# Attention phase: a shorter opening before the first head pair, with its remaining row maxima and transposes moved into that pair's own unit slots

A Trainium2 kernel in raw Bass, reviewed for correctness before it was run.

## The reference

~~~python
import jax, jax.numpy as jnp
from jax import lax
import numpy as np
D_MODEL = 1024
BATCH = 1
SEQ = 2048
DEPTH = 2
DEC_BATCH = 8
DEC_SEQ = 1
PAST_LEN = 512
PAGE_SIZE = 128
N_A = DEPTH // 2
N_B = DEPTH - N_A
H_A = 4
DK_A = D_MODEL // 2 // H_A
DV_A = D_MODEL // H_A
DK_TOT = H_A * DK_A
DV_TOT = H_A * DV_A
GATE_RANK = 16
GATE_TAU = 16.0
GLA_CHUNK = 64
GLA_IN = 2 * DK_TOT + 2 * DV_TOT + GATE_RANK
HD_B = 64
H_B = D_MODEL // HD_B
D_B = H_B * HD_B
KV_OUT = 2 * D_B + H_B
Q_BLOCK = 128
EPS = 1e-6
kernel_name = "yoco_gla_fox_decoder_step"
def rms_norm(x):
    xf = x.astype(jnp.float32)
    return (xf * lax.rsqrt(jnp.mean(xf * xf, axis=-1, keepdims=True) + EPS)).astype(x.dtype)
def ada_params(c, w, b, n):
    mod = jax.nn.silu(c) @ w + b
    return jnp.split(mod[:, None, :], n, axis=-1)
def gla_scan(q, k, v, loga, s0, chunk):
    f32 = jnp.float32
    B, L, H, DK = q.shape
    DV = v.shape[-1]
    n = L // chunk
    def to_chunks(t):
        return t.astype(f32).reshape(B, n, chunk, H, t.shape[-1]).transpose(1, 0, 3, 2, 4)
    qc, kc, vc, gc = to_chunks(q), to_chunks(k), to_chunks(v), to_chunks(loga)
    causal = jnp.tril(jnp.ones((chunk, chunk), dtype=bool))[None, None, :, :, None]
    def step(s, inp):
        qi, ki, vi, gi = inp
        b = jnp.cumsum(gi, axis=2)
        diff = jnp.where(causal, b[:, :, :, None, :] - b[:, :, None, :, :], -jnp.inf)
        att = jnp.einsum('bhik,bhjk,bhijk->bhij', qi, ki, jnp.exp(diff))
        o = jnp.einsum('bhij,bhjv->bhiv', att, vi) + jnp.einsum('bhik,bhkv->bhiv', qi * jnp.exp(b), s)
        b_last = b[:, :, -1:, :]
        s_new = jnp.exp(b_last[:, :, 0, :, None]) * s + jnp.einsum('bhjk,bhjv->bhkv', ki * jnp.exp(b_last - b), vi)
        return s_new, o
    s_fin, oc = lax.scan(step, s0.astype(f32), (qc, kc, vc, gc))
    o = oc.transpose(1, 0, 3, 2, 4).reshape(B, L, H, DV)
    return o, s_fin
def gla_mixer(h, s0, w_in, w_g2, b_g, onorm, w_out, chunk):
    B, L, _ = h.shape
    proj = h @ w_in
    q, k, v, g, z = jnp.split(proj, [DK_TOT, 2 * DK_TOT, 2 * DK_TOT + DV_TOT, 2 * DK_TOT + 2 * DV_TOT], axis=-1)
    q = q.reshape(B, L, H_A, DK_A) * (DK_A ** -0.5)
    k = k.reshape(B, L, H_A, DK_A)
    v = v.reshape(B, L, H_A, DV_A)
    loga = (jax.nn.log_sigmoid((z @ w_g2 + b_g).astype(jnp.float32)) / GATE_TAU).reshape(B, L, H_A, DK_A)
    o, s = gla_scan(q, k, v, loga, s0, chunk)
    o = rms_norm(o.astype(h.dtype)) * onorm
    o = o.reshape(B, L, DV_TOT) * jax.nn.silu(g)
    return o @ w_out, s
def fox_shared_kv(x, c, kv_ada_w, kv_ada_b, w_kv, b_f, k_norm):
    B, L, _ = x.shape
    shift, scale = ada_params(c, kv_ada_w, kv_ada_b, 2)
    u = rms_norm(x) * (1 + scale) + shift
    p = u @ w_kv
    k = rms_norm(p[..., :D_B].reshape(B, L, H_B, HD_B)) * k_norm
    v = p[..., D_B:2 * D_B].reshape(B, L, H_B, HD_B)
    logf = jax.nn.log_sigmoid((p[..., 2 * D_B:] + b_f).astype(jnp.float32))
    return k, v, logf
def fox_mixer(h, k_all, v_all, f_all, past, w_in, q_norm, w_out):
    B, L, _ = h.shape
    T = k_all.shape[1]
    proj = h @ w_in
    q = rms_norm(proj[..., :D_B].reshape(B, L, H_B, HD_B)) * q_norm * (HD_B ** -0.5)
    g = proj[..., D_B:]
    f_q = f_all[:, past:]
    f_k = f_all.transpose(0, 2, 1)
    qb = Q_BLOCK if L % Q_BLOCK == 0 else L
    nb = L // qb
    kpos = jnp.arange(T)
    def block(args):
        i, q_blk, fq_blk = args
        qpos = past + i * qb + jnp.arange(qb)
        s = jnp.einsum('bqhd,bkhd->bhqk', q_blk, k_all, preferred_element_type=jnp.float32)
        s = s + fq_blk.transpose(0, 2, 1)[..., None] - f_k[:, :, None, :]
        s = jnp.where((kpos[None, :] <= qpos[:, None])[None, None], s, -jnp.inf)
        p = jax.nn.softmax(s, axis=-1)
        return jnp.einsum('bhqk,bkhd->bqhd', p.astype(v_all.dtype), v_all)
    q_blocks = q.reshape(B, nb, qb, H_B, HD_B).swapaxes(0, 1)
    fq_blocks = f_q.reshape(B, nb, qb, H_B).swapaxes(0, 1)
    o = lax.map(block, (jnp.arange(nb), q_blocks, fq_blocks))
    o = o.swapaxes(0, 1).reshape(B, L, D_B)
    return (o * jax.nn.silu(g)) @ w_out
def trunk(x, c, s_gla, k_past, v_past, logf_past, gla_chunk, ada_w, ada_b, gla_w_in, gla_w_g2, gla_b_g,
          gla_onorm, gla_w_out, kv_ada_w, kv_ada_b, w_kv, b_f, k_norm, fox_w_in, q_norm, fox_w_out):
    past = k_past.shape[1]
    new_s = []
    for layer in range(DEPTH):
        if layer == N_A:
            k_new, v_new, logf_new = fox_shared_kv(x, c, kv_ada_w, kv_ada_b, w_kv, b_f, k_norm)
            k_all = jnp.concatenate([k_past.astype(k_new.dtype), k_new], axis=1)
            v_all = jnp.concatenate([v_past.astype(v_new.dtype), v_new], axis=1)
            f_all = jnp.cumsum(jnp.concatenate([logf_past.astype(jnp.float32), logf_new], axis=1), axis=1)
        shift, scale, gate = ada_params(c, ada_w[layer], ada_b[layer], 3)
        h = rms_norm(x) * (1 + scale) + shift
        if layer < N_A:
            out, s = gla_mixer(h, s_gla[layer], gla_w_in[layer], gla_w_g2[layer], gla_b_g[layer],
                               gla_onorm[layer], gla_w_out[layer], gla_chunk)
            new_s.append(s)
        else:
            j = layer - N_A
            out = fox_mixer(h, k_all, v_all, f_all, past, fox_w_in[j], q_norm[j], fox_w_out[j])
        x = x + gate * out
    return x, jnp.stack(new_s), k_new, v_new, logf_new
def setup_inputs(seed: int = 0) -> dict:
    key = jax.random.key(seed)
    ks = jax.random.split(key, 32)
    f32 = jnp.float32
    n_pages = PAST_LEN // PAGE_SIZE
    used = DEC_BATCH * n_pages
    n_pool = used + (used + 3) // 4
    nrm = lambda k, shape, s: jax.random.normal(k, shape, f32) * s
    page_table = jax.random.permutation(ks[0], n_pool)[:used].reshape(DEC_BATCH, n_pages).astype(jnp.int32)
    return {
        "x_prompt": nrm(ks[1], (BATCH, SEQ, D_MODEL), 1.0),
        "x_sample": nrm(ks[2], (DEC_BATCH, DEC_SEQ, D_MODEL), 1.0),
        "c_prompt": nrm(ks[3], (BATCH, D_MODEL), 1.0),
        "c_sample": nrm(ks[4], (DEC_BATCH, D_MODEL), 1.0),
        "state_gla": nrm(ks[5], (N_A, DEC_BATCH, H_A, DK_A, DV_A), 1.0),
        "cache_k": nrm(ks[6], (n_pool, PAGE_SIZE, H_B, HD_B), 1.0),
        "cache_v": nrm(ks[7], (n_pool, PAGE_SIZE, H_B, HD_B), 1.0),
        "cache_logf": jax.nn.log_sigmoid(3.5 + nrm(ks[8], (n_pool, PAGE_SIZE, H_B), 1.5)),
        "page_table": page_table,
        "ada_w": nrm(ks[9], (DEPTH, D_MODEL, 3 * D_MODEL), 0.5 * D_MODEL ** -0.5),
        "ada_b": nrm(ks[10], (DEPTH, 3 * D_MODEL), 0.02),
        "gla_w_in": nrm(ks[11], (N_A, D_MODEL, GLA_IN), D_MODEL ** -0.5),
        "gla_w_g2": nrm(ks[12], (N_A, GATE_RANK, DK_TOT), GATE_RANK ** -0.5),
        "gla_b_g": nrm(ks[13], (N_A, DK_TOT), 0.1),
        "gla_onorm": 1.0 + nrm(ks[14], (N_A, DV_A), 0.02),
        "gla_w_out": nrm(ks[15], (N_A, DV_TOT, D_MODEL), DV_TOT ** -0.5),
        "kv_ada_w": nrm(ks[16], (D_MODEL, 2 * D_MODEL), 0.5 * D_MODEL ** -0.5),
        "kv_ada_b": nrm(ks[17], (2 * D_MODEL,), 0.02),
        "w_kv": nrm(ks[18], (D_MODEL, KV_OUT), D_MODEL ** -0.5),
        "b_f": jax.random.uniform(ks[19], (H_B,), f32, 1.0, 6.0),
        "k_norm": 1.0 + nrm(ks[20], (HD_B,), 0.02),
        "fox_w_in": nrm(ks[21], (N_B, D_MODEL, 2 * D_B), D_MODEL ** -0.5),
        "q_norm": 1.0 + nrm(ks[22], (N_B, HD_B), 0.02),
        "fox_w_out": nrm(ks[23], (N_B, D_B, D_MODEL), D_B ** -0.5),
    }
def reference(x_prompt, x_sample, c_prompt, c_sample, state_gla, cache_k, cache_v, cache_logf, page_table,
              ada_w, ada_b, gla_w_in, gla_w_g2, gla_b_g, gla_onorm, gla_w_out, kv_ada_w, kv_ada_b, w_kv, b_f,
              k_norm, fox_w_in, q_norm, fox_w_out):
    bp = x_prompt.shape[0]
    bs = page_table.shape[0]
    s0 = jnp.zeros((N_A, bp, H_A, DK_A, DV_A), jnp.float32)
    k0 = jnp.zeros((bp, 0, H_B, HD_B), x_prompt.dtype)
    v0 = jnp.zeros((bp, 0, H_B, HD_B), x_prompt.dtype)
    lf0 = jnp.zeros((bp, 0, H_B), jnp.float32)
    y_prompt, s_p, k_p, v_p, lf_p = trunk(
        x_prompt, c_prompt, s0, k0, v0, lf0, GLA_CHUNK, ada_w, ada_b, gla_w_in, gla_w_g2, gla_b_g,
        gla_onorm, gla_w_out, kv_ada_w, kv_ada_b, w_kv, b_f, k_norm, fox_w_in, q_norm, fox_w_out)
    k_past = cache_k[page_table].reshape(bs, -1, H_B, HD_B)
    v_past = cache_v[page_table].reshape(bs, -1, H_B, HD_B)
    lf_past = cache_logf[page_table].reshape(bs, -1, H_B)
    y_sample, s_s, k_s, v_s, lf_s = trunk(
        x_sample, c_sample, state_gla, k_past, v_past, lf_past, 1, ada_w, ada_b, gla_w_in, gla_w_g2, gla_b_g,
        gla_onorm, gla_w_out, kv_ada_w, kv_ada_b, w_kv, b_f, k_norm, fox_w_in, q_norm, fox_w_out)
    return (y_prompt, y_sample, s_p, s_s, k_p, v_p, lf_p, k_s, v_s, lf_s)
_drawn_inputs = setup_inputs
def setup_inputs(seed=0):
    import zlib
    import numpy as np
    out = dict(_drawn_inputs(seed))
    spreads = {}
    factors = {'cache_logf': 3.871, 'gla_onorm': 8.0, 'k_norm': 2.93, 'q_norm': 8.0}
    for name, (base, spread) in spreads.items():
        noise = np.random.default_rng([zlib.crc32(name.encode()), seed]).standard_normal(out[name].shape)
        drawn = base * np.exp(spread * noise) if base else spread * noise
        out[name] = __import__('jax').numpy.asarray(drawn.astype(out[name].dtype))
    for name, factor in factors.items():
        out[name] = (out[name] * factor).astype(out[name].dtype)
    return out
~~~

## The kernel before

This version passed the check below.

Parts that the change does not touch are left out, as marked.

~~~python
from contextlib import ExitStack
import concourse.bass as bass
from concourse import mybir
P = 128
NB = 512
F32 = mybir.dt.float32
F32R = mybir.dt.float32r
BF16 = mybir.dt.bfloat16
I32 = mybir.dt.int32
ALU = mybir.AluOpType
ACT = mybir.ActivationFunctionType
AX = mybir.AxisListType
ds = bass.ds
EPS = 1e-6
GATE_TAU = 16.0
LINES = 4
HIDE = -1e30
class Names:
    pass
def col_blocks(w, j):
    return w.rearrange("(k p) n -> p k n", p=P)[:, :, ds(j * NB, NB)]
def make_constants(nc, g):
# ... lines 23 to 45 left out
def modulation_phase(nc, g):
    D, K, NC = g.D, g.K, g.NS + 1
    DEEP = 4
# ... lines 49 to 54 left out
    N = len(blocks)
    with ExitStack() as st:
        sb = lambda n, s, d=F32: st.enter_context(nc.sbuf_tensor(n, s, d))
# ... lines 58 to 74 left out
        TURNS = NB // P
        with nc.Block() as block:
            @block.sync
            def _(sp):
# ... lines 79 to 89 left out
                for w, b in sources:
                    n = b.shape[1]
                    sp.dma_start(bias[0:NC, at:at + n], b.broadcast_to([NC, n])).then_inc(bias_loaded, 16)
                    at += n
                for n in range(DEEP, N):
# ... lines 95 to 120 left out
            def _(pe):
# ... lines 122 to 128 left out
                def project(n):
# ... lines 130 to 136 left out
                    mm.then_inc(w_used, 1)
                def turn(n):
                    pe.wait_ge(parts_ready, n + 1)
                    if n >= 2:
# ... lines 141 to 186 left out
XS = 4
# ... lines 188 to 197 left out
STRIP, STRIPS = 32, 4
SAMPLE_AFTER = 2
# ... lines 200 to 215 left out
def projection_phase(nc, g, name, x_rows, x_sample, shift_block, scale_block, plan, loads=(), gate=None, turned_x=None, sums=False):
    D, K, T, NT, NS, NC = g.D, g.K, g.T, g.NT, g.NS, g.NS + 1
    HD = g.HD
    UB = NT + 1
    ROUNDS = NT // LINES
    NG = T // NB
# ... lines 222 to 229 left out
    R = NB // P
    with ExitStack() as st:
        sb = lambda n, s, d=F32: st.enter_context(nc.sbuf_tensor(f"{name}_{n}", s, d))
# ... lines 233 to 263 left out
        if sums:
            HB = g.HB
# ... lines 266 to 272 left out
            SUM_TILES, TOTALS, F_PARTS = {t: range(4 * t - 4, 4 * t) for t in range(1, 5)}, 6, {8 + G: G for G in range(NG)}
            assert NT == 16 and NG == 4
        if gate:
            z_cols = gate.w2.shape[0]
            GROUP = P // NG
# ... lines 278 to 298 left out
        if wide_logf:
            p_logf, HB = plan[-1], g.HB
            W = NT * HB
# ... lines 302 to 316 left out
        def w2_load(sp):
            for q in range(NG):
                for part_ in range(2):
                    at = q * GROUP + part_ * z_cols
                    sp.dma_start(w2[at:at + z_cols], gate.w2).then_inc(w2_loaded, 16)
        def piece_store(sp, i):
            sp.wait_ge(gate_done, i + 1)
# ... lines 324 to 437 left out
        def gates_values(dve):
# ... lines 439 to 452 left out
            dve.wait_ge(gates_chain, 3)
            dve.scalar_tensor_tensor(a_gates, x_gates, -1.0, x_gates, ALU.mult, ALU.max).then_inc(gates_chain, 1)
            dve.scalar_tensor_tensor(a_gates_s, x_gates_s, -1.0, x_gates_s, ALU.mult, ALU.max).then_inc(gates_chain, 1)
            dve.wait_ge(gates_ln, 2)
            dve.scalar_tensor_tensor(g.logf_all[:, 0:W], x_gates, 0.0, a_gates, ALU.min, ALU.subtract).then_inc(gates_made, 1)
# ... lines 458 to 482 left out
        def forget_sums(dve, t):
# ... lines 484 to 490 left out
            if t == TOTALS:
                dve.wait_ge(sums_made, NT)
                for a in range(2):
                    dve.tensor_copy(ends[:, a * NT // 2:(a + 1) * NT // 2], F[a][:, P - 1:T // 2:P]).then_inc(sums_made, 1)
                dve.wait_ge(sums_made, NT + 2)
                dve.tensor_tensor_scan(totals[:, :], one_row[:, 0:NT], ends[:, :], 0.0, ALU.mult, ALU.add).then_inc(sums_made, 1)
                dve.wait_ge(sums_made, NT + 3)
                for part_, before in ((F[0][:, P:], totals[:, 0:NT // 2 - 1]), (F[1], totals[:, NT // 2 - 1:NT - 1])):
# ... lines 499 to 501 left out
            if t in F_PARTS:
                G = F_PARTS[t]
# ... lines 504 to 511 left out
        def sums_store(sp, t):
# ... lines 513 to 516 left out
            if t in F_PARTS:
                G = F_PARTS[t]
# ... lines 519 to 923 left out
def gla_projections(nc, g):
    w = g.i.gla_w_in[0]
    with ExitStack() as st:
        b_g = st.enter_context(nc.sbuf_tensor("b_g", [P, g.HA], F32))
# ... lines 928 to 950 left out
def gla_phase(nc, g):
    D, K, NT, NS, HA, DV = g.D, g.K, g.NT, g.NS, g.HA, g.DV
    Q4, HALF = P // 4, P // 2
    NC = NS + 1
    with ExitStack() as st:
        sb = lambda n, s, d=F32: st.enter_context(nc.sbuf_tensor(f"gl_{n}", s, d))
# ... lines 957 to 971 left out
        S = sb("S", [P, HA, DV])
# ... lines 973 to 1014 left out
        FIRST = 2
# ... lines 1016 to 1024 left out
        with nc.Block() as block:
# ... lines 1026 to 1323 left out
            def _(dve):
                def prepare(c):
# ... lines 1326 to 1332 left out
                    dve.wait_ge(diff_chain, c + 1)
                    dve.tensor_scalar(d_own[:, :, :], d_own[:, :, :], 80.0 * GATE_TAU, -80.0 * GATE_TAU, ALU.min, ALU.max).then_inc(diff_done, 1)
                    difference(d_near, HALF, Q4 - 1).then_inc(diff_done, 1)
                    difference(d_far, P, HALF - 1).then_inc(diff_done, 1)
# ... lines 1337 to 1469 left out
def kv_projections(nc, g):
    with ExitStack() as st:
        norm = st.enter_context(nc.sbuf_tensor("k_norm_rows", [P, g.HD], F32))[:, :]
        bias = st.enter_context(nc.sbuf_tensor("b_f_rows", [P, g.HB], F32))[:, :]
# ... lines 1474 to 1484 left out
def fox_projections(nc, g):
    with ExitStack() as st:
        norm = st.enter_context(nc.sbuf_tensor("q_norm_rows", [P, g.HD], F32))[:, :]
# ... lines 1488 to 1493 left out
def attention_phase(nc, g):
    T, NT, HD, HB, NG = g.T, g.NT, g.HD, g.HB, g.T // NB
    R = NB // P
    exp_units = [(G, i) for G in range(NG) for i in range(R * G + R)]
    UN = len(exp_units)
    units_to = lambda G: R * (G + 1) * (G + 2) // 2
    PAIRS = HB // 2
    PG = g.PAGES
    assert PG == 4 and PAIRS == g.NS and PAIRS % 2 == 0
    OWN, NEXT, LAST, CARRIED = 0, 1, 2, 3
    maxima_of = lambda G: [("max", t, c) for t in range(R * G, R * G + R) for c in range(G + 1)]
    last_maxima = [("max", t, c) for c in range(NG) for t in range(T // P - R, T // P)]
    ahead = [f for G in range(NG - 1) for f in maxima_of(G)]
    AHEAD = len(ahead)
    max_slots = list(enumerate([(OWN, f) for f in last_maxima] + [(NEXT, f) for f in ahead]))
    turn_slots = {0: (CARRIED, "m_row", 2, 0), 2: (LAST, "sum", 3, 0), 3: (LAST, "pick", 3, 0), 4: (LAST, "spread", 3, 0),
                  6: (OWN, "sum", 0, 0), 7: (OWN, "pick", 0, 0), 8: (OWN, "spread", 0, 0),
                  9: (NEXT, "turn", 0, 0), 11: (NEXT, "turn", 0, 1), 13: (NEXT, "turn", 1, 0), 14: (OWN, "sum", 1, 0), 15: (OWN, "pick", 1, 0),
                  16: (OWN, "spread", 1, 0), 17: (OWN, "m_row", 3, 0), 18: (NEXT, "turn", 1, 1),
                  21: (NEXT, "turn", 2, 0), 23: (NEXT, "m_row", 0, 0), 25: (NEXT, "turn", 2, 1),
                  26: (OWN, "sum", 2, 0), 27: (OWN, "pick", 2, 0), 28: (OWN, "spread", 2, 0), 30: (NEXT, "m_row", 1, 0),
                  32: (NEXT, "turn", 3, 0), 35: (NEXT, "turn", 3, 1)}
    def slots_with(*whose):
        slots, n_turn = [[] for _ in range(UN)], 0
        for e, (who, (kind, a, b)) in max_slots:
            if who in whose:
                slots[e].append((who, kind, a, b, e + AHEAD - (UN if who == NEXT else 0)))
                if e + 1 == len(max_slots) or (a, b) in ((R * G + R - 1, G) for G in range(NG)):
                    slots[e].append((who, "m_max", a // R, 0, 0))
        for e in range(UN):
            if e in turn_slots and turn_slots[e][0] in whose:
                slots[e].append(turn_slots[e] + (n_turn,))
                n_turn += 1
        return slots, n_turn
    first_slots, n_max, FIRST = [], 0, 0
    for f in [("turn", 0, 0), ("turn", 0, 1), ("turn", 1, 0)] + ahead[0:2] + [("turn", 1, 1)] + ahead[2:4] + \
            [("m_max", 0, 0), ("turn", 2, 0)] + ahead[4:6] + [("m_row", 0, 0)] + ahead[6:8] + [("turn", 2, 1)] + ahead[8:12] + \
            [("m_max", 1, 0), ("turn", 3, 0)] + ahead[12:15] + [("m_row", 1, 0)] + ahead[15:18] + [("turn", 3, 1)] + \
            ahead[18:24] + [("m_max", 2, 0), ("m_row", 2, 0)]:
        first_slots.append((OWN,) + f + ((n_max if f[0] == "max" else FIRST),))
        n_max += f[0] == "max"
        FIRST += f[0] in ("turn", "m_row")
    start_slots, AT_START = slots_with(OWN, NEXT)
    mid_slots, EACH = slots_with(LAST, CARRIED, OWN, NEXT)
    end_slots, _ = slots_with(LAST, CARRIED, OWN)
    tail_slots = [(LAST,) + f[1:4] + (n,) for n, f in enumerate(f for f in turn_slots.values() if f[0] == LAST)]
    AT_END = sum(f[1] in ("sum", "pick", "spread", "m_row") for slot in end_slots for f in slot)
    MAXIMA, TURNS = ("max", "m_max"), ("turn", "m_row", "sum", "pick", "spread")
    assert UN - 1 not in turn_slots
    page_at = (1, 10, 20, 31)
    score_at = (5, 7, 12, 14, 27, 29, 36, 38)
    f_slots = (R, 2 * R, 3 * R, 4 * R)
    PT = 5
    with ExitStack() as st:
        sb = lambda n, s, d=F32: st.enter_context(nc.sbuf_tensor(f"at_{n}", s, d))
        sem = lambda n: g.sem(f"at_{n}")
        rows = [sb(f"{n}_rows", [P, NT, P]) for n in "qk"]
        hi = [[sb(f"{n}T_hi{u}", [P, T], F32R) for u in range(2)] for n in "qk"]
        lo = [[sb(f"{n}T_lo{u}", [P, T], F32R) for u in range(2)] for n in "qk"]
        more = [[sb(f"{n}_more{u}", [P, T], F32R) for u in range(2)] for n in "qk"]
        f_wide = sb("f_wide", [P, 2, T])
        max_seen = sb("max_seen", [P, UN])
        ones, zero = sb("ones", [P, P // 4]), sb("zero", [P, 1])
        sum_rows, pick = sb("sum_rows", [P, NB // 2]), sb("pick", [P, 4])
        v = [sb(f"v{u}", [P, NT, P]) for u in range(2)]
        p_tile = [sb(f"p{s}", [P, 2, NB]) for s in range(PT)]
        p_sum = [sb(f"p_sum{s}", [P, 2, NB]) for s in range(2)]
        chunk_max = sb("chunk_max", [P, 2, R, NG])
        m = sb("m", [P, 2 * R])
        m_hi, m_lo = sb("m_hi", [2 * R, P], F32R), sb("m_lo", [2 * R, P], F32R)
        o_raw = [sb(f"o_raw{s}", [P, NB]) for s in range(2)]
        spread, o = sb("spread", [P, NB]), sb("o", [P, NB])
        share = [sb(f"share{s}", [P, 2 * R]) for s in range(2)]
        q_sample = [sb(f"q_sample{u}", [P, g.D]) for u in range(2)]
        page = [sb(f"page{w}", [P, g.D]) for w in range(2)]
        table = sb("table", [1, g.NS * PG], I32)
# ... lines 1570 to 1574 left out
        max_chain = sem("max_chain")
        turn_full, turn_hi, turn_used = sem("turn_full"), sem("turn_hi"), sem("turn_used")
        max_full, max_done, m_ready, m_chain = sem("max_full"), sem("max_done"), sem("m_ready"), sem("m_chain")
        m_stored = sem("m_stored")
        st_full, p_ready, p_used, p_added = sem("st_full"), sem("p_ready"), sem("p_used"), sem("p_added")
# ... lines 1580 to 1586 left out
        pair_of = lambda b: bank(b, 2).rearrange("p (a c) -> p a c", a=2)
        bank_st, bank_max, bank_o, bank_turn = (0, 2), 4, bank(6), bank(7)
        first_max = lambda n: (bank_max, bank_st[0])[n % 2]
        first_turn = lambda n: (bank_turn, bank_o)[n % 2]
        def following(j, u):
            return (j, 1) if u == 0 else (j + 1, 0)
        def previous(j, u):
            return (j, 0) if u == 1 else (j - 1, 1)
        def whose(who, j, u):
            return following(j, u) if who == NEXT else previous(j, u) if who == LAST else (j, u)
        is_first = lambda j, u: u == 0 and isinstance(j, int) and j == 0
        is_last = lambda j, u: u == 1 and isinstance(j, int) and j == PAIRS // 2 - 1
        def slots_of(j, u):
            return start_slots if is_first(j, u) else end_slots if is_last(j, u) else mid_slots
        def before(j, u):
            return FIRST if is_first(j, u) else FIRST + AT_START - EACH + EACH * (2 * j + u)
        AFTER = FIRST + AT_START + EACH * (PAIRS - 2) + AT_END
# ... lines 1604 to 1621 left out
        CLEARED = len(clears)
        clears += more_clears(1)
        with nc.Block() as block:
            @block.sync
            def _(sp):
# ... lines 1627 to 1644 left out
                def filler(j, u, base, kind, G, b, n):
                    if kind != "m_row":
                        return
                    sp.wait_ge(turn_used, base + n + 1 + 1)
                    for a in range(2):
                        for row, src in ((0, m_hi), (1, m_lo)):
                            at = a * HD + row
                            sp.dma_start(more[0][u][at:at + 1, G * NB:(G + 1) * NB].bitcast(F32)
                                         .rearrange("a (r c) -> a r c", c=P), src[a * R:(a + 1) * R, :].bitcast(F32))\
                                .then_inc(m_stored, 16)
                def store_o(j, u, base, G, n):
                    sp.wait_ge(turn_used, base + n + 1 + 1)
                    sp.dma_start(g.o_foxT[ds((2 * j + u) * P, P), G * NB:(G + 1) * NB], o[:, :])\
                      .then_inc(o_stored[G % 2], 16)
                def load_page(j, u, w):
                    number = sp.value_load(table[0:1, ds(PG * (2 * j + u) + w, 1)], min_val=0, max_val=g.POOL - 1)
                    sp.dma_start(g.lf_pages[:, w, ds((2 * j + u) * HB, HB)],
                                 g.i.cache_logf[ds(number, 1)].rearrange("a s h -> (a s) h")).then_inc(lf_loaded, 16)
                    sp.wait_ge(page_done, PG * (2 * j + u) + w + 1)
                    sp.dma_start(page[w % 2][:, :], g.i.cache_k[ds(number, 1)].rearrange("a s h d -> (a s) (h d)"))\
                        .then_inc(page_loaded[w % 2], 16)
                def step(j, u):
                    is_more = not is_last(j, u)
                    if is_more:
                        nxt = following(j, u)
                        sp.wait_ge(turn_full, before(j, u))
                        load_rows(*nxt)
                        sp.wait_ge(max_full, UN * (2 * j + u) + AHEAD + 3)
                        if is_first(j, u):
                            sp.wait_ge(cleared, len(clears))
                        load_f(*nxt)
                        load_v(*nxt)
                        sp.wait_ge(page_done, PG * (2 * j + u) + 2)
                        load_q_sample(*nxt)
                    for e in range(UN):
                        if is_more and e in f_slots:
                            sp.wait_ge(max_done, UN * (2 * j + u) + AHEAD + R * f_slots.index(e) + R + 1)
                            load_f_wide(*nxt, f_slots.index(e))
                        for who, kind, a, b, n in slots_of(j, u)[e]:
                            if kind == "spread":
                                store_o(*whose(who, j, u), before(j, u), a, n)
                            elif kind not in ("sum", "pick"):
                                filler(*whose(who, j, u), before(j, u), kind, a, b, n)
                        if e in (score_at[1], score_at[3]):
                            load_page(j, u, 2 + (e == score_at[3]))
                        if is_more and e in (score_at[5], score_at[7]):
                            load_page(*nxt, (e == score_at[7]) * 1)
                sp.dma_start(table[:, :], g.i.page_table.rearrange("(a b) n -> a (b n)", a=1)).then_inc(table_loaded, 16)
                load_rows(0, 0)
                load_q_sample(0, 0)
                for c in range(NG):
                    load_f_wide(0, 0, c)
                load_v(0, 0)
                sp.wait_ge(cleared, CLEARED)
                load_f(0, 0)
                for who, kind, a, b, n in first_slots:
                    filler(0, 0, 0, kind, a, b, n)
                sp.wait_ge(table_loaded, 16)
                load_page(0, 0, 0)
                load_page(0, 0, 1)
                run_steps(step)
                for who, kind, a, b, n in tail_slots:
                    if kind == "spread":
                        store_o(PAIRS // 2 - 1, 1, AFTER, a, n)
                sp.wait_ge(lf_loaded, 16 * g.NS * PG)
# ... lines 1710 to 1712 left out
            def _(pe):
                def masks(bank_at, col, hide):
                    for a in range(2):
                        pe.matmul(bank(bank_at + a)[:, col:col + P], g.ident16[:, :], hide[:, :], start=True, stop=False,
                                  skip_group_check=True)
                def two_heads(bank_at, cols, left, right, l_cols, r_cols, first, last):
                    for a in range(2):
                        mm = pe.matmul(bank(bank_at + a)[:, cols], left[half[a], l_cols], right[half[a], r_cols],
                                       start=first, stop=last, skip_group_check=True)
                    return mm
                def turn(j, u, base, a, b, n, at=bank_turn, spare=0):
                    if (a, b) == (0, 0):
                        pe.wait_ge(rows_loaded, 32 * (2 * j + u) + 32)
                    pe.wait_ge(turn_used, base + n + 1 - spare)
                    for r in range(R):
                        mm = pe.transpose(at[:, r * P:(r + 1) * P], rows[b][:, R * a + r, :], g.ident[:, :])
                    mm.then_inc(turn_full, 1)
                def max_wait(j, u, t, c, n, spare=0):
                    h = 2 * j + u
                    if t % R == 0 and c == 0:
                        pe.wait_ge(turn_hi, 2 * NG * h + 2 * (t // R) + 2)
                    pe.wait_ge(max_done, UN * h + n + 1 - spare)
                def maxima(j, u, t, c, at=bank_max):
                    w = min(NB, (t + 1) * P - c * NB)
                    keys, diagonal = slice(c * NB, c * NB + w), c == t // R
                    two_heads(at, slice(0, w), hi[0][u], hi[1][u], slice(t * P, (t + 1) * P), keys, not diagonal, True)\
                        .then_inc(max_full, 1)
                def m_row(j, u, base, G, n, at=bank_turn, spare=0):
                    pe.wait_ge(m_ready, NG * (2 * j + u) + G + 1 + 1)
                    pe.wait_ge(turn_used, base + n + 1 - spare)
                    pe.matmul(at[0:2 * R, 0:P], m[:, :], g.ident[:, :], start=True, stop=True).then_inc(turn_full, 1)
                def sums(j, u, base, G, n):
                    pe.wait_ge(p_added, UN * (2 * j + u) + units_to(G) + PT)
                    pe.wait_ge(turn_used, base + n + 1)
                    for b in range(4):
                        strip, half_ = slice(P // 4 * b, P // 4 * (b + 1)), slice(b // 2 * NB // 2, (b // 2 + 1) * NB // 2)
                        mm = pe.matmul(bank_turn[strip, 0:NB // 2], ones[:, :], p_sum[G % 2][:, b % 2, half_], start=True, stop=True)
                    mm.then_inc(turn_full, 1)
                def pick_sums(j, u, base, G, n):
                    pe.wait_ge(turn_used, base + n + 1)
                    columns = bank_turn[:, 0:2 * R].rearrange("p (h r a) -> p h r a", h=2, r=2)
                    for r in range(2):
                        mm = pe.matmul(columns[:, :, r, :], sum_rows[:, r * P:(r + 1) * P],
                                       pick[:, :].rearrange("p (h a) -> p h a", h=2), start=True, stop=True)
                    mm.then_inc(turn_full, 1)
                def spread_out(j, u, base, G, n):
                    pe.wait_ge(spread_ready, NG * (2 * j + u) + G + 1)
                    for r in range(R):
                        mm = pe.transpose(bank_turn[:, r * P:(r + 1) * P], spread[:, r * P:(r + 1) * P], g.ident[:, :])
                    mm.then_inc(turn_full, 1)
                def logits_wait(j, u, e):
                    h = 2 * j + u
# ... lines 1765 to 1767 left out
                    if i == 0:
                        pe.wait_ge(m_stored, 64 * (NG * h + G) + 64 + 64)
                    pe.wait_ge(p_ready, UN * h + e + 2)
                def logits(j, u, e):
                    G, i = exp_units[e]
                    skip = max(0, i - R * G) * P
                    keys, queries, cols = slice(i * P, (i + 1) * P), slice(G * NB + skip, (G + 1) * NB), slice(skip, NB)
                    b = bank_st[e % 2]
# ... lines 1776 to 1779 left out
                def weigh_v(j, u, e):
                    h = 2 * j + u
                    G, i = exp_units[e]
                    if e == 0:
                        pe.wait_ge(v_loaded[u], 16 * j + 16)
                    if i == 0:
                        pe.wait_ge(o_copied, NG * h + G + 1)
                    pe.wait_ge(p_ready, UN * h + e + 1 + 2)
                    skip = max(0, i - R * G) * P
                    for a in range(2):
                        mm = pe.matmul(bank_o[half[a], skip:NB], v[u][:, i, half[a]], p_tile[e % PT][:, a, skip:NB],
                                       start=(i == 0), stop=(i == R * G + R - 1), skip_group_check=True)
                    mm.then_inc(p_used, 1)
                def turn_op(j, u, base, kind, a, b, n):
                    if kind == "turn":
                        turn(j, u, base, a, b, n)
                    if kind == "m_row":
                        m_row(j, u, base, a, n)
                    if kind == "sum":
                        sums(j, u, base, a, n)
                    if kind == "pick":
                        pick_sums(j, u, base, a, n)
                    if kind == "spread":
                        spread_out(j, u, base, a, n)
                def max_unit(j, u, e):
                    for who, kind, t, c, n in slots_of(j, u)[e]:
                        if kind == "max":
                            at = whose(who, j, u)
                            max_wait(*at, t, c, n)
                            if c == t // R:
                                masks(bank_max, t % R * P, g.hide_qk)
                            maxima(*at, t, c)
                def turn_unit(j, u, e):
                    for who, kind, a, b, n in slots_of(j, u)[e]:
                        turn_op(*whose(who, j, u), before(j, u), kind, a, b, n)
                def two_units(j, u, e):
                    logits_wait(j, u, e)
                    for s in (e, e + 1):
                        G, i = exp_units[s]
                        if i >= R * G:
                            masks(bank_st[s % 2], (i - R * G) * P, g.hide_kq)
                    max_unit(j, u, e)
                    logits(j, u, e)
                    logits(j, u, e + 1)
                    max_unit(j, u, e + 1)
                    turn_unit(j, u, e)
                    if e:
                        weigh_v(j, u, e - 2)
                        weigh_v(j, u, e - 1)
                    elif not is_first(j, u):
                        weigh_v(*previous(j, u), UN - 2)
                        weigh_v(*previous(j, u), UN - 1)
                    turn_unit(j, u, e + 1)
                def step(j, u):
                    for e in range(0, UN, 2):
                        two_units(j, u, e)
                pe.sem_inc(p_used, PT)
                for who, kind, a, b, n in first_slots:
                    if kind == "turn":
                        turn(0, 0, 0, a, b, n, first_turn(n), 1 if n else 0)
                    if kind == "max":
                        max_wait(0, 0, a, b, n, 1 if n else 0)
                        if b == a // R:
                            masks(first_max(n), a % R * P, g.hide_qk)
                        maxima(0, 0, a, b, first_max(n))
                    if kind == "m_row":
                        m_row(0, 0, 0, a, n, first_turn(n), 1)
                pe.wait_ge(max_done, AHEAD + 1)
                pe.wait_ge(turn_used, FIRST + 1)
                pe.wait_ge(cleared, CLEARED)
                run_steps(step)
                weigh_v(PAIRS // 2 - 1, 1, UN - 2)
                weigh_v(PAIRS // 2 - 1, 1, UN - 1)
                for who, kind, a, b, n in tail_slots:
                    turn_op(PAIRS // 2 - 1, 1, AFTER, kind, a, b, n)
            @block.scalar
            def _(act):
                def filler(j, u, base, kind, a, b, n, at=bank_turn):
                    if kind == "sum":
                        act.wait_ge(turn_full, base + n + 1)
                        act.activation(sum_rows[:, :], bank_turn[:, 0:NB // 2], ACT.Copy).then_inc(turn_used, 1)
                    if kind != "turn":
                        return
                    act.wait_ge(turn_full, base + n + 1)
                    act.activation(hi[b][u][:, a * NB:(a + 1) * NB], at, ACT.Copy).then_inc(turn_hi, 1)
                def exponential(j, u, e):
                    h = 2 * j + u
                    G, i = exp_units[e]
                    skip = max(0, i - R * G) * P
                    act.wait_ge(st_full, UN * h + e + 1)
                    act.wait_ge(p_used, UN * h + e + 1)
                    act.wait_ge(p_added, UN * h + e + 1)
                    act.activation(p_tile[e % PT][:, :, skip:NB], pair_of(bank_st[e % 2])[:, :, skip:NB], ACT.Exp)\
                       .then_inc(p_ready, 1)
                def copy_o(j, u, G):
                    h = 2 * j + u
                    act.wait_ge(p_used, UN * h + units_to(G) + PT)
                    if G >= 2 or not is_first(j, u):
                        act.wait_ge(turn_used, use_done("spread", j, u, G - 2) + 1)
                    act.activation(o_raw[G % 2][:, :], bank_o, ACT.Copy).then_inc(o_copied, 1)
                def step(j, u):
                    for e in range(0, UN, 2):
                        exponential(j, u, e)
                        exponential(j, u, e + 1)
                        for who, kind, a, b, n in slots_of(j, u)[e]:
                            filler(*whose(who, j, u), before(j, u), kind, a, b, n)
                        if e == 0 and not is_first(j, u):
                            copy_o(*previous(j, u), NG - 1)
                        for G in range(NG - 1):
                            if units_to(G) == e:
                                copy_o(j, u, G)
                        for who, kind, a, b, n in slots_of(j, u)[e + 1]:
                            filler(*whose(who, j, u), before(j, u), kind, a, b, n)
                act.sem_inc(p_ready, 2)
# ... lines 1894 to 1901 left out
            def _(dve):
                def filler(j, u, base, kind, a, b, n, at=lambda n: bank_max, turn_at=lambda n: bank_turn):
# ... lines 1904 to 1909 left out
                    if kind == "max":
                        t, c = a, b
                        w = min(NB, (t + 1) * P - c * NB)
                        if t % R == 0 and c == 0:
                            dve.wait_ge(m_ready, NG * h + t // R + 1)
                        dve.wait_ge(max_full, UN * h + n + 1)
                        dve.wait_ge(f_wide_loaded[c], 16 * h + 16)
                        dve.tensor_copy(max_seen[:, n:n + 1], g.one[:, :])
                        for a in range(2):
                            op = dve.tensor_tensor_reduce(pair_of(at(n))[:, a, 0:w], pair_of(at(n))[:, a, 0:w], f_wide[:, a, c * NB:c * NB + w],
                                                          1.0, -3.0e38, ALU.subtract, ALU.max, chunk_max[:, a, t % R, c:c + 1])
                        op.then_inc(max_done, 1)
                    if kind == "m_max":
                        G = a
                        dve.wait_ge(max_done, UN * h + units_to(G) + 1)
                        dve.tensor_reduce(m[:, :].rearrange("p (a r) -> p a r", a=2), chunk_max[:, :, :, 0:G + 1], AX.X, ALU.max)\
                           .then_inc(m_ready, 1)
                    if kind == "m_row":
                        G = a
                        dve.wait_ge(turn_full, base + n + 1)
                        dve.wait_ge(m_stored, 64 * (NG * h + G) + 64)
                        src = turn_at(n)[0:2 * R, 0:P]
# ... lines 1932 to 1942 left out
                def invert(j, u, base, G, n):
                    h, s = 2 * j + u, G % 2
                    dve.wait_ge(turn_full, base + n + 1)
                    dve.reciprocal(share[s][:, :], bank_turn[:, 0:2 * R]).then_inc(turn_used, 1)
                    dve.wait_ge(turn_used, base + n + 1 + 1)
                    dve.tensor_copy(spread[:, :].rearrange("p (r d) -> p r d", d=HD),
                                    share[s][:, :].unsqueeze(2).broadcast_to([P, 2 * R, HD])).then_inc(spread_ready, 1)
                def finish(j, u, base, G, n):
                    h, s = 2 * j + u, G % 2
                    dve.wait_ge(turn_full, base + n + 1)
                    dve.wait_ge(o_copied, NG * h + G + 1 + 1)
                    dve.wait_ge(o_stored[1 - s], 16 * (NG // 2 * h + (G + 1) // 2) + 16)
# ... lines 1955 to 1989 left out
            def _(pool):
# ... lines 1991 to 1994 left out
                def add(j, u, e):
# ... lines 1996 to 2000 left out
                    if i == (1 if G else 0) and (G >= 2 or not is_first(j, u)):
                        pool.wait_ge(turn_full, use_done("sum", j, u, G - 2))
                    pool.wait_ge(p_ready, UN * h + e + 1 + 2)
                    if i == 0:
                        pool.tensor_tensor(p_sum[s][:, :, :], p_tile[e % PT][:, :, :],
# ... lines 2006 to 2009 left out
                    else:
                        pool.wait_ge(p_added, UN * h + e + PT)
                        pool.tensor_tensor(p_sum[s][:, :, skip:NB], p_sum[s][:, :, skip:NB], p_tile[e % PT][:, :, skip:NB],
                                           ALU.add).then_inc(p_added, 1)
# ... lines 2014 to 2026 left out
def output_phase(nc, g):
    D, K, NT, NS, HB, HD, PG = g.D, g.K, g.NT, g.NS, g.HB, g.HD, g.PAGES
    UNITS, S, STRIP = NT + 1, PG * P, P // PG
    SAMPLE = NT
    CH = 4
    weigh_after = lambda n: n - 1 if 0 <= n - 1 < NS else None
    gather_after = lambda n: n - 2 if 0 <= n - 2 < NS else None
    TURN_AFTER = NS + 3
    with ExitStack() as st:
        sb = lambda n, s, d=F32: st.enter_context(nc.sbuf_tensor(f"out_{n}", s, d))
# ... lines 2037 to 2084 left out
        with nc.Block() as block:
# ... lines 2086 to 2144 left out
            def _(pool):
                pool.memset(in_page[:, :, :], 1.0).then_inc(masks, 1)
                pool.memset(ones[:, :], 1.0).then_inc(masks, 1)
                pool.wait_ge(masks, 2)
                pool.memset(in_page[:, :, 0:1], 0.0).then_inc(masks, 1)
                pool.memset(pT[:, :, :, :], 0.0).then_inc(pads, 1)
                pool.memset(own_head[:, :], 0.0).then_inc(pads, 1)
# ... lines 2152 to 2241 left out
            def _(dve):
# ... lines 2243 to 2285 left out
                dve.wait_ge(loaded, 64)
                dve.wait_ge(masks, 3)
                dve.wait_ge(turned, 1)
                dve.tensor_tensor(q_row[:, :], q_row[:, :], k_row[:, :], ALU.mult).then_inc(chain, 1)
# ... lines 2290 to 2306 left out
                dve.wait_ge(chain, 8)
                dve.tensor_reduce(m[:, :], logit[:, :], AX.X, ALU.max).then_inc(chain, 1)
                dve.wait_ge(chain, 9)
                dve.tensor_scalar(logit[:, :], logit[:, :], m[:, :], None, ALU.subtract).then_inc(chain, 1)
# ... lines 2311 to 2345 left out
def build(nc, inp, out):
    with ExitStack() as ctx:
        g = Names()
        g.i, g.o = inp, out
        g.keep = lambda n, s, d=F32: ctx.enter_context(nc.sbuf_tensor(n, s, d))
        sems = []
        def sem(name):
            sems.append(nc.alloc_semaphore(name))
# ... lines 2354 to 2360 left out
        g.psum = ctx.enter_context(nc.psum_tensor("psum", [P, 8 * NB], F32))
# ... lines 2362 to 2371 left out
        T, D, NS, K = g.T, g.D, g.NS, g.K
        dram = lambda n, s: nc.dram_tensor(n, s, F32, kind="Internal").ap()
# ... lines 2374 to 2377 left out
        QK = g.HA * g.DK
# ... lines 2379 to 2390 left out
        with ExitStack() as st:
            until_attention = lambda n, s: st.enter_context(nc.sbuf_tensor(n, s, F32))
# ... lines 2393 to 2400 left out
        with ExitStack() as st:
            g.scores = st.enter_context(nc.sbuf_tensor("scores", [P, g.PAGES, P], F32))
            g.lf_pages = st.enter_context(nc.sbuf_tensor("lf_pages", [P, g.PAGES, P], F32))
            run(attention_phase)
            run(output_phase)
def kernel(x_prompt, x_sample, c_prompt, c_sample, state_gla, cache_k, cache_v, cache_logf, page_table, ada_w,
# ... lines 2407 to 2413 left out
    def load(name, a):
        arrays[f"in_{name}"] = a = np.ascontiguousarray(a)
        return nc.dram_tensor(f"in_{name}", a.shape, mybir.dt.from_np(a.dtype), kind="ExternalInput").ap()
    def store(name, shape):
        shapes[name] = shape
        return nc.dram_tensor(f"out_{name}", shape, F32, kind="ExternalOutput").ap()
# ... lines 2420 to 2461 left out
~~~

## The change

The opening of the attention phase runs 24 row maxima, eight transposes and three maximum rows before any exponential can start. The change keeps what query groups 0 and 1 need and group 2's two transposes (12 maxima, six transposes, two maximum rows). The rest goes into the first pair's 40 units through its own slot table, with two maxima in twelve of the even units. The SP waits and the `f_wide` reload slots of the first pair are moved to match, so exponentials start earlier and later pairs keep their schedule.

~~~diff
--- before.py
+++ after.py
@@ -1527,23 +1527,45 @@
         return slots, n_turn
     first_slots, n_max, FIRST = [], 0, 0
     for f in [("turn", 0, 0), ("turn", 0, 1), ("turn", 1, 0)] + ahead[0:2] + [("turn", 1, 1)] + ahead[2:4] + \
             [("m_max", 0, 0), ("turn", 2, 0)] + ahead[4:6] + [("m_row", 0, 0)] + ahead[6:8] + [("turn", 2, 1)] + ahead[8:12] + \
-            [("m_max", 1, 0), ("turn", 3, 0)] + ahead[12:15] + [("m_row", 1, 0)] + ahead[15:18] + [("turn", 3, 1)] + \
-            ahead[18:24] + [("m_max", 2, 0), ("m_row", 2, 0)]:
+            [("m_max", 1, 0), ("m_row", 1, 0)]:
         first_slots.append((OWN,) + f + ((n_max if f[0] == "max" else FIRST),))
         n_max += f[0] == "max"
         FIRST += f[0] in ("turn", "m_row")
-    start_slots, AT_START = slots_with(OWN, NEXT)
+    start_turns = {0: (OWN, "turn", 3, 0), 1: (OWN, "turn", 3, 1), 6: (OWN, "sum", 0, 0), 7: (OWN, "pick", 0, 0), 8: (OWN, "spread", 0, 0),
+                   9: (OWN, "m_row", 2, 0), 11: (NEXT, "turn", 0, 0), 12: (NEXT, "turn", 0, 1), 13: (NEXT, "turn", 1, 0),
+                   14: (OWN, "sum", 1, 0), 15: (OWN, "pick", 1, 0), 16: (OWN, "spread", 1, 0), 18: (NEXT, "turn", 1, 1),
+                   20: (NEXT, "turn", 2, 0), 21: (NEXT, "turn", 2, 1), 22: (OWN, "m_row", 3, 0), 25: (NEXT, "m_row", 0, 0),
+                   26: (OWN, "sum", 2, 0), 27: (OWN, "pick", 2, 0), 28: (OWN, "spread", 2, 0), 30: (NEXT, "m_row", 1, 0),
+                   32: (NEXT, "turn", 3, 0), 35: (NEXT, "turn", 3, 1)}
+    BEGUN = units_to(1)
+    two_maxima = (0, 2, 4, 6, 8, 10, 12, 22, 24, 26, 28, 30)
+    def first_pair_slots():
+        todo = [(OWN, f, BEGUN + n) for n, f in enumerate(ahead[BEGUN:] + last_maxima)] + [(NEXT, f, n) for n, f in enumerate(ahead)]
+        ends = {("max", R * G + R - 1, G) for G in range(NG)}
+        slots, n_turn = [[] for _ in range(UN)], 0
+        for e in range(UN):
+            for _ in range(1 + (e in two_maxima)):
+                who, f, n = todo.pop(0)
+                slots[e].append((who,) + f + (n,))
+                if f in ends:
+                    slots[e].append((who, "m_max", f[1] // R, 0, 0))
+            if e in start_turns:
+                slots[e].append(start_turns[e] + (n_turn,))
+                n_turn += 1
+        assert not todo
+        return slots, n_turn
+    start_slots, AT_START = first_pair_slots()
     mid_slots, EACH = slots_with(LAST, CARRIED, OWN, NEXT)
     end_slots, _ = slots_with(LAST, CARRIED, OWN)
     tail_slots = [(LAST,) + f[1:4] + (n,) for n, f in enumerate(f for f in turn_slots.values() if f[0] == LAST)]
     AT_END = sum(f[1] in ("sum", "pick", "spread", "m_row") for slot in end_slots for f in slot)
     MAXIMA, TURNS = ("max", "m_max"), ("turn", "m_row", "sum", "pick", "spread")
     assert UN - 1 not in turn_slots
     page_at = (1, 10, 20, 31)
     score_at = (5, 7, 12, 14, 27, 29, 36, 38)
-    f_slots = (R, 2 * R, 3 * R, 4 * R)
+    first_f_slots, later_f_slots = (11, 13, 17, 21), (R, 2 * R, 3 * R, 4 * R)
     PT = 5
     with ExitStack() as st:
         sb = lambda n, s, d=F32: st.enter_context(nc.sbuf_tensor(f"at_{n}", s, d))
         sem = lambda n: g.sem(f"at_{n}")
@@ -1666,18 +1688,20 @@
                 def step(j, u):
                     is_more = not is_last(j, u)
                     if is_more:
                         nxt = following(j, u)
-                        sp.wait_ge(turn_full, before(j, u))
+                        sp.wait_ge(turn_full, before(j, u) + 2 * is_first(j, u))
                         load_rows(*nxt)
-                        sp.wait_ge(max_full, UN * (2 * j + u) + AHEAD + 3)
                         if is_first(j, u):
                             sp.wait_ge(cleared, len(clears))
+                        else:
+                            sp.wait_ge(max_full, UN * (2 * j + u) + AHEAD + 3)
                         load_f(*nxt)
                         load_v(*nxt)
                         sp.wait_ge(page_done, PG * (2 * j + u) + 2)
                         load_q_sample(*nxt)
                     for e in range(UN):
+                        f_slots = first_f_slots if is_first(j, u) else later_f_slots
                         if is_more and e in f_slots:
                             sp.wait_ge(max_done, UN * (2 * j + u) + AHEAD + R * f_slots.index(e) + R + 1)
                             load_f_wide(*nxt, f_slots.index(e))
                         for who, kind, a, b, n in slots_of(j, u)[e]:
@@ -1800,16 +1824,15 @@
                     if kind == "pick":
                         pick_sums(j, u, base, a, n)
                     if kind == "spread":
                         spread_out(j, u, base, a, n)
-                def max_unit(j, u, e):
-                    for who, kind, t, c, n in slots_of(j, u)[e]:
-                        if kind == "max":
-                            at = whose(who, j, u)
-                            max_wait(*at, t, c, n)
-                            if c == t // R:
-                                masks(bank_max, t % R * P, g.hide_qk)
-                            maxima(*at, t, c)
+                def max_unit(j, u, e, nth):
+                    for who, kind, t, c, n in [f for f in slots_of(j, u)[e] if f[1] == "max"][nth:nth + 1]:
+                        at = whose(who, j, u)
+                        max_wait(*at, t, c, n)
+                        if c == t // R:
+                            masks(bank_max, t % R * P, g.hide_qk)
+                        maxima(*at, t, c)
                 def turn_unit(j, u, e):
                     for who, kind, a, b, n in slots_of(j, u)[e]:
                         turn_op(*whose(who, j, u), before(j, u), kind, a, b, n)
                 def two_units(j, u, e):
@@ -1817,12 +1840,13 @@
                     for s in (e, e + 1):
                         G, i = exp_units[s]
                         if i >= R * G:
                             masks(bank_st[s % 2], (i - R * G) * P, g.hide_kq)
-                    max_unit(j, u, e)
+                    max_unit(j, u, e, 0)
                     logits(j, u, e)
+                    max_unit(j, u, e, 1)
                     logits(j, u, e + 1)
-                    max_unit(j, u, e + 1)
+                    max_unit(j, u, e + 1, 0)
                     turn_unit(j, u, e)
                     if e:
                         weigh_v(j, u, e - 2)
                         weigh_v(j, u, e - 1)
@@ -1843,9 +1867,9 @@
                             masks(first_max(n), a % R * P, g.hide_qk)
                         maxima(0, 0, a, b, first_max(n))
                     if kind == "m_row":
                         m_row(0, 0, 0, a, n, first_turn(n), 1)
-                pe.wait_ge(max_done, AHEAD + 1)
+                pe.wait_ge(max_done, BEGUN + 1)
                 pe.wait_ge(turn_used, FIRST + 1)
                 pe.wait_ge(cleared, CLEARED)
                 run_steps(step)
                 weigh_v(PAIRS // 2 - 1, 1, UN - 2)
~~~

## The check

The check is the build for the chip, then a run in the instruction-level simulator with its race detector on. The run must end, and the outputs must be finite and agree with the reference within bounds. The ways it can end:

A. it passes
B. a data race: two accesses to the same memory (SBUF, PSUM or DRAM) that nothing orders, a PSUM bank conflict among them
C. a semaphore race: a wait that different increments can meet, or an increment or clear that is not ordered with a wait and can change what the wait sees
D. deadlock or hang: instructions wait on each other for ever, whether the build finds the cycle, the simulator stops, or the run times out
E. NaN or inf turns up in an output or on the way
F. wrong values: finite, but they differ from the reference by more than the check allows
G. a read of memory that was never written or still holds another tile's data, or an access out of bounds
H. the build refuses the kernel: no space, an operand or instruction that the hardware rules do not allow, or a check of the builder such as low-precision accumulation
I. the chip stops the program with an error

## The review, before the run

Sizes: NT=16, R=4, NG=4, UN=40, and `units_to` gives 4, 12, 24, 40. AHEAD=24 and BEGUN=12.

**Counts.** The opening now holds six turns and two `m_row`, so FIRST=8. `start_turns` has 23 entries, so FIRST+AT_START=31, the same as the old 11+20, and `before` for later pairs is unchanged. The first pair must place 12+16+24=52 maxima. It has 40+12=52 places, so `assert not todo` holds. `max_unit(..., nth)` issues both maxima of an even unit, and every odd unit has one.

**Where the maxima land.** Group 2 ends at e=7, so `m_row` 2 at 9 precedes the `m_stored` wait of unit 12. Group 3 ends at e=20, so `m_row` 3 at 22 precedes unit 24. The next pair's groups end at 23, 28 and 39, with `m_row` 0 and 1 at 25 and 30.

**hi/lo.** Maximum (12,0) falls at e=8 and needs `turn_hi` 8, which slots 0 and 1 supply. The next pair's (0,0), (4,0) and (8,0) fall at 21, 24 and 29. Their turns are at 11/12, 13/18 and 20/21. Group 3's `lo` precedes unit 24, because `m_row` 3 waits on `turn_used`. Safe.

**rows.** `before(j, u) + 2 * is_first(j, u)` is 10, so all eight own turns have been read before the reload. Safe.

**f_wide.** Chunk c is free after 24+4(c+1) own maxima, reached at e=10, 12, 16 and 20. Reloads at 11, 13, 17 and 21 wait for exactly that `max_done`. Safe.

**Dropped `max_full` wait.** It protected `more` and `v` of an earlier pair, and the first pair has none. `load_f` still waits on `cleared`. It also follows `turn_full` 10, which PE raises after `logits_wait(0)`. Safe.

**PSUM.** `max_done` BEGUN+1 and `turn_used` FIRST+1 free the banks borrowed by `first_max` and `first_turn`. Inside the step, `bank_max` and `bank_turn` stay serial. Safe.

**Deadlock.** SP's waits at 7, 9, 11, 13, 14, 17, 21 and 22 each depend on earlier PE and DVE work. No cycle found.

**p_sum and o_raw.** The body of `use_done` is not shown. Slots 26 to 35 keep their distance from the end of the step. A lookup in `slots_of` and an offset in the later pairs' numbering both give safe counts.

**The single `m` tile (least trust).** `m_max` writes `m` after only `dve.wait_ge(max_done, UN * h + units_to(G) + 1)`. PE reads it in `pe.matmul(at[0:2 * R, 0:P], m[:, :], ...)`. `m_max` itself waits on no semaphore that says that PE has finished reading. The one protection is DVE program order: the DVE `m_row` filler waits on `turn_full` before a later `m_max` runs.

Later pairs leave room, with `m_row` 3 at 17 and the next `m_max` at 19, in different unit pairs. In the new table `m_row` 3 is at 22 and the next pair's `m_max` 0 is at 23, inside one `two_units` call.

PE issues the maximum of unit 23 before `turn_unit(22)`, so `max_full` for that maximum does not cover the read of `m`. If DVE also takes both units' MAXIMA before their TURNS, `m_max` overwrites `m` with nothing ordering it after PE's `m_row` 3. The `m_ready` wait in `m_row` was already met by `m_max` 3.

The DVE step loop is hidden. The MAXIMA/TURNS split and PE's pairwise order suggest that grouping. If DVE instead finishes slot 22 before slot 23, its `turn_full` wait orders the two accesses and the tile is safe. Values would probably survive in timing, since the small matmul starts while DVE is still reducing. The race detector would object anyway.

**Numerics and shapes.** The same maxima with the same masks are computed, and no operand shape changes.

Chances: A 0.40, B 0.48, C 0.03, D 0.04, E 0.01, F 0.02, G 0.01, H 0.01, I 0.00.

Forecast: B

## The result

The version failed with a data race.

~~~text
RaceCondition: Single-core race (core 0)
WRITE(at_m) without proper synchronization with prior op READ(at_m) which is PE instruction #8335, but this WRITE is only synchronized with PE instructions through #8334.
Prior Instruction I-16052 :  PE Matmult wait:S[at_turn_used]>=24 out=[dt.float32@psum_set+3584:[[4096, 8], [1, 128]]] in=[dt.float32@ident_set:[[128, 128], [1, 128]], dt.float32@at_m_set:[[8, 128], [1, 8]]] start_tensor_calc=True stop_tensor_calc=True tile_size=(128, 32) tile_position=(0, 0)  update:S[at_turn_full]++1
Current Instruction I-23484 : DVE TensorReduce wait:S[at_max_done]>=45 out=[dt.float32@at_m_set:[[8, 128], [1, 8]]] in=[dt.float32@at_chunk_max_set:[[32, 128], [4, 8], [1, 1]]] op=AluOpType.max axis=AxisListType.X  update:S[at_m_ready]++1
~~~

## The repair

A later version passed the same check. Against the failing version:

~~~diff
--- before.py
+++ after.py
@@ -1529,19 +1529,19 @@
     for f in [("turn", 0, 0), ("turn", 0, 1), ("turn", 1, 0)] + ahead[0:2] + [("turn", 1, 1)] + ahead[2:4] + \
             [("m_max", 0, 0), ("turn", 2, 0)] + ahead[4:6] + [("m_row", 0, 0)] + ahead[6:8] + [("turn", 2, 1)] + ahead[8:12] + \
             [("m_max", 1, 0), ("m_row", 1, 0)]:
         first_slots.append((OWN,) + f + ((n_max if f[0] == "max" else FIRST),))
         n_max += f[0] == "max"
         FIRST += f[0] in ("turn", "m_row")
     start_turns = {0: (OWN, "turn", 3, 0), 1: (OWN, "turn", 3, 1), 6: (OWN, "sum", 0, 0), 7: (OWN, "pick", 0, 0), 8: (OWN, "spread", 0, 0),
                    9: (OWN, "m_row", 2, 0), 11: (NEXT, "turn", 0, 0), 12: (NEXT, "turn", 0, 1), 13: (NEXT, "turn", 1, 0),
                    14: (OWN, "sum", 1, 0), 15: (OWN, "pick", 1, 0), 16: (OWN, "spread", 1, 0), 18: (NEXT, "turn", 1, 1),
-                   20: (NEXT, "turn", 2, 0), 21: (NEXT, "turn", 2, 1), 22: (OWN, "m_row", 3, 0), 25: (NEXT, "m_row", 0, 0),
+                   20: (NEXT, "turn", 2, 0), 21: (OWN, "m_row", 3, 0), 22: (NEXT, "turn", 2, 1), 25: (NEXT, "m_row", 0, 0),
                    26: (OWN, "sum", 2, 0), 27: (OWN, "pick", 2, 0), 28: (OWN, "spread", 2, 0), 30: (NEXT, "m_row", 1, 0),
                    32: (NEXT, "turn", 3, 0), 35: (NEXT, "turn", 3, 1)}
     BEGUN = units_to(1)
     two_maxima = (0, 2, 4, 6, 8, 10, 12, 22, 24, 26, 28, 30)
     def first_pair_slots():
         todo = [(OWN, f, BEGUN + n) for n, f in enumerate(ahead[BEGUN:] + last_maxima)] + [(NEXT, f, n) for n, f in enumerate(ahead)]
         ends = {("max", R * G + R - 1, G) for G in range(NG)}
         slots, n_turn = [[] for _ in range(UN)], 0
         for e in range(UN):
~~~

## Why

**The fault.** `m` is one tile shared by every group and pair. DVE writes it in `m_max`, after only `dve.wait_ge(max_done, UN * h + units_to(G) + 1)`. PE reads it in `m_row`. The new first-pair table places `22: (OWN, "m_row", 3, 0)` and lets the next pair's first `m_max` fall in slot 23, inside the same `two_units` call.

**Naming the two instructions.** The first pair has base FIRST = 8, since the opening now holds six turns and two `m_row`. In `start_turns` the entry at 22 is the sixteenth, so n = 15. Its wait `pe.wait_ge(turn_used, base + n + 1 - spare)` becomes 8 + 15 + 1 = 24. That is the tool's `wait:S[at_turn_used]>=24`, so the prior instruction is the first pair's `m_row` of group 3.

The writer waits on `at_max_done` 45. For h = 1 and G = 0 the formula gives 40 + 4 + 1 = 45, which is the next pair's `m_max` 0. Units 0 to 20 take 21 + 7 = 28 maxima, which are the 28 of the first pair that the opening left over. Unit 21 takes the next pair's n = 0, unit 22 takes n = 1 and 2, and unit 23 takes n = 3. Group 0 ends there, so `m_max` 0 is appended to slot 23.

**Order of events.** For e = 22, PE issues the maxima of units 22 and 23 and then `turn_unit(j, u, e)`, which holds the `m_row`. The highest `max_full` that DVE needs for slot 23 is raised before the `m_row` matmul. The tool agrees: the write is synchronised through PE #8334, and the read is #8335.

The DVE filler for that `m_row` would have waited for `turn_full` 8 + 15 + 1 = 24. That increment comes from the reading matmul itself. Had the filler run before `m_max` 0, the write would have been ordered. The message therefore implies that DVE ran `m_max` 0 first. The DVE step loop is left out, so its exact grouping is inferred.

**The repair.** It exchanges two entries: `21: (OWN, "m_row", 3, 0)` and `22: (NEXT, "turn", 2, 1)`. The `m_row` now belongs to the call for units 20 and 21. PE issues it before the maxima of units 22 and 23, so the `max_full` that DVE awaits for those maxima also covers the read of `m`.

The move cures the race, because an increment that DVE already waits for before `m_max` 0 now comes after the read in PE order. The other half of the exchange only gives the turn the freed slot. That turn is still early enough, since the first maximum that waits for it through `turn_hi`, the next pair's (8, 0), falls in unit 29. The repair touches no other line.

The version before the change had the same safe distance: `m_row` 3 at 17, and the next pair's `m_max` 0 at 19, in a later call.

The evidence does not settle whether any value was overwritten, because the run stopped at the race. It also does not show whether a second fault lay behind it in the failing version. The repaired version passed with only this exchange.

## On a chip

The missing order is real on a chip: the Trainium skill's page "Trainium Architecture — The Big Picture" says that engines run in parallel and that unsynchronised access to the same memory is a hazard. If PE fell behind, `m_row` could read the next pair's maxima in place of group 3's. Whether timing would hide this, and what the wrong maxima would do to the output, was not run.

## The review in hindsight

The review was right. The deciding step put `m_row` 3 at 22 and the next pair's `m_max` 0 at 23 "inside one `two_units` call", then noticed that "PE issues the maximum of unit 23 before `turn_unit(22)`, so `max_full` for that maximum does not cover the read of `m`." The tool's numbers 24 and 45 name exactly these two instructions.

It left open whether DVE takes both units' maxima before their turns. The lines that decide this are left out, and the message implies that `m_max` 0 did run first.

One sentence is too narrow: "The one protection is DVE program order". A `max_full` raised by a maximum that PE issues after the `m_row`, and awaited by DVE before `m_max`, protects the tile as well, and the repair secures that. The review used this idea two paragraphs later without listing it as a protection.

The remark that values "would probably survive in timing" was not run.

## What to carry to other kernels

When a hand-written slot table is rearranged, list every tile that has a single copy and check the distance from each read to the next write. The order may rest on which group of slots the two entries share and not on a semaphore named for the tile. Compare the order in which the reading engine issues its work with the increment that the writer awaits: an increment raised just before the read does not cover it. In the repair the awaited increment sits on a later matmul, and matmuls complete in program order. Check also which kind of instruction carries the increment: the Trainium skill's page "PSUM — Partial Sum Buffer" says that an increment on a trailing nop, which the sequencer executes, can fire while an earlier matmul is still in flight.
